# Two-layer modulated network: gated matrix mixer, latent attention, gated feed-forward

A Trainium2 kernel in Tile, and a series of changes to it. Each change is traced through the code, then its result is given.

Weights stream from DRAM through `Stream`: `_load` brings a chunk into a ring slot, `_split` turns it into high and low float32r halves, and `mm3` forms a product from three matmuls accumulated in PSUM. The ring of load slots changes along the way: from `("vt2", 0, 0)` it borrows slots of `acc`, `ar`, `ar1` and `u`, and from a `fout0` chunk it borrows `acc`, `ar1` and `junk`. Between the matmuls of the main phases, `tick` resumes generators such as `x_sums` and `ada_all`; the latter multiplies streamed `adaT` tiles by two broadcast rows `bc` to form the modulation vectors. In `w_v` seven block products built from sums of blocks replace eight, so `_sum` combines three loaded raw chunks, writing the `vt2` tile as a fourth, before they are split. Tile orders all engines from data dependences and gives tiles of one tag their slots in the order in which the code first writes them.

## The inputs

The reference program's inputs, by name, type and shape:

~~~text
x: float32 [1, 256, 1024]
c: float32 [1, 1024]
ctx: float32 [1, 256, 1024]
c_ctx: float32 [1024]
ada_w: float32 [2, 1024, 6144]
ada_b: float32 [2, 6144]
ln_g: float32 [2, 2, 1024]
ln_b: float32 [2, 2, 1024]
ffn_w_in: float32 [2, 1024, 5632]
ffn_conv_w: float32 [2, 3, 2816]
ffn_conv_b: float32 [2, 2816]
ffn_w_out: float32 [2, 2816, 1024]
m_w_up: float32 [1, 1024, 2048]
m_conv_w: float32 [1, 3, 2048]
m_conv_b: float32 [1, 2048]
m_w_qk: float32 [1, 2048, 2048]
m_w_v: float32 [1, 2048, 2048]
m_w_gates: float32 [1, 2, 2048, 8]
m_b_gates: float32 [1, 2, 8]
m_w_og: float32 [1, 1024, 2048]
m_norm_g: float32 [1, 2048]
m_w_out: float32 [1, 2048, 1024]
a_w_dq: float32 [1, 1024, 384]
a_q_norm: float32 [1, 384]
a_w_uq: float32 [1, 384, 1536]
a_w_dkv: float32 [1, 1024, 320]
a_kv_norm: float32 [1, 256]
a_w_ukv: float32 [1, 256, 2048]
a_w_out: float32 [1, 1024, 1024]
g_w_qk: float32 [0, 1024, 1024]
g_w_v: float32 [0, 1024, 1024]
g_w_r: float32 [0, 1024, 1024]
g_w_a1: float32 [0, 2, 1024, 16]
g_w_a2: float32 [0, 2, 16, 512]
g_b_a: float32 [0, 2, 512]
g_norm_g: float32 [0, 1024]
g_w_out: float32 [0, 1024, 1024]
~~~

## The kernel

This version passes the check below. Parts that the changes do not touch are left out, as marked.

~~~python
import numpy as np
from contextlib import ExitStack
import concourse.bass as bass
import concourse.tile as tile
from concourse import mybir
F32 = mybir.dt.float32
F32R = mybir.dt.float32r
I32 = mybir.dt.int32
AF = mybir.ActivationFunctionType
ALU = mybir.AluOpType
AX = mybir.AxisListType
D = 1024
SEQ = 256
CTX = 256
T = SEQ + CTX
DEPTH = 2
GRID_W = 64
EPS = 1e-6
ALPHA = float((2 * DEPTH) ** 0.25)
F = 2816
NF = F // 128
H0 = 4
H1 = 8
DN, DR, DV = 128, 64, 128
ROPE_BASE = 10000.0
NEG = -1e30
CW = 1024
NB, NRAW, NU, NS = 3, 3, 31, 15
SUMS = 5
AHEAD = 8
QA, QB, QC = 2, 4, 6
PA, PB, PC = 0, 2, 4
VE = {1: (3, 0), 2: (3, 0), 3: (3, 0)}
ADA_U, ADA_T, ADA_Q, ADA_M, ADA_F = 1, 0.8, 1.6, 0.6, 1.3
NUP = 5
GROUPS = ((0, 2), (2, 4), (4, 6), (6, 8))
LOADS = [(c[0], int(c[1])) for c in "a0 r0 r1 x0 r2 a1 r3 r4 x1 a2 x2 x3 a3".split()]
STEPS = [(c[0], int(c[1])) for c in (
    "S0 W0 A0 D3 T0 D6 M0 W1 W2 S1 00 01 W3 W4 A1 03 T1 M1 02 04 10 11 S2 A2 12 T2 M2 13 14 21 "
    "S3 20 A3 24 T3 22 23 M3 31 32 33 34 30").split()]
TAIL = {"mout": 4, "fout0": 6, "aout": 7, "fout1": 6}
WIDE = {"mout": 5, "fout0": 6, "aout": 7, "fout1": 10}
def _stat(w, m, kt0, nkt):
    k = w.shape[0] // 128
    a = w.reshape(k, 128, w.shape[1])[kt0:kt0 + nkt, :, m * 128:(m + 1) * 128]
    return a.transpose(1, 0, 2).reshape(128, nkt * 128)
def _mov(w, kt0, nkt):
    k = w.shape[0] // 128
    return w.reshape(k, 128, w.shape[1])[kt0:kt0 + nkt].transpose(1, 0, 2).reshape(128, -1)
def _plan():
    ids, order = {}, []
    def add(key, cols, wide=False):
        if key not in ids:
            ids[key] = (len(ids), cols)
        order.append((key, wide))
    for m in range(16):
# ... lines 57 to 102 left out
def _pack(i):
# ... lines 104 to 115 left out
    for key, (n, cols) in ids.items():
# ... lines 117 to 149 left out
        ws[n, :, :cols] = b
    def col(a):
        a = np.asarray(a)
        k = a.shape[-1] // 128
        a = a.reshape(a.shape[:-1] + (k, 128))
        return np.moveaxis(a, -1, 0).reshape(128, -1)
# ... lines 156 to 177 left out
    cl = np.tile(np.arange(GRID_W, dtype=np.float32), rows)
# ... lines 179 to 184 left out
    rope = np.stack([np.tile(cc, (1, H1)), np.tile(ss, (1, H1))], 0).astype(np.float32)
    tok = np.concatenate([i["ctx"][0], i["x"][0]], 0)
    tokT = np.ascontiguousarray(tok.T.reshape(8, 128, T))
    arrays = {
        "ws": ws, "sm": np.ascontiguousarray(sm), "rope": np.ascontiguousarray(rope),
        "tok": np.ascontiguousarray(tok), "tokT": tokT,
        "ada_w": np.ascontiguousarray(i["ada_w"]),
        "adaT": np.ascontiguousarray(i["ada_w"].transpose(0, 2, 1)).reshape(2, 6, 8, 128, D),
        "crow": np.stack([i["c"][0], i["c_ctx"]]),
        "ln_g": np.ascontiguousarray(i["ln_g"]).reshape(4, D),
# ... lines 195 to 197 left out
class Stream:
    def __init__(self, k, ids, order, ws):
        self.k, self.ids, self.order, self.ws = k, ids, order, ws
        self.n = len(order)
        self.nl = self.ns = self.nu = 0
        self.live, self.kept = [], []
        self.limit = self.n
        self.raw, self.hl, self.tags = {}, {}, {}
        self.nsum = 0
        keys = [x[0] for x in order]
        self.bufs = [(0, [("raw", NRAW)] * NRAW)]
        self.bufs.append((keys.index(("vt2", 0, 0)), [("acc", 2)] * 2 + [("ar", 2), ("ar", 2), ("ar1", 1)] + [("u", NU)] * 3 + self.bufs[0][1]))
        self.bufs.append((keys.index(("gates", 0, 0)), self.bufs[0][1]))
        self.bufs.append((keys.index(("fout0", 0, 8)), self.bufs[-1][1] + [("acc", 2)] * 2 + [("ar1", 1), ("junk", 1)]))
        self.bufs.append((keys.index(("aout", 0, 0)), self.bufs[-1][1] + [("ar", 2)] * 2))
    def ring(self, j):
        return [x for x in self.bufs if x[0] <= j][-1]
    def skip(self, n):
        self.nl = self.ns = self.nu = n
    def _room(self):
        if self.nl >= self.n:
            return False
        j0, ring = self.ring(self.nl)
        tag = ring[(self.nl - j0) % len(ring)][0]
        return [self.tags[j] for j in self.raw].count(tag) < [x[0] for x in ring].count(tag)
    def _load(self):
# ... lines 224 to 226 left out
        j0, ring = self.ring(j)
        tag, bufs = ring[(j - j0) % len(ring)]
        t = k.pool.tile([128, CW], F32, tag=tag, name="raw", bufs=bufs)
        if key[0] == "vt4":
            k.nc.sync.dma_start(t, k.t2d[key[1]][key[2]])
            k.nc.gpsimd.dma_start(t, self.ws[n], accum_op=ALU.add)
        elif key[0] != "vt2":
            k.nc.sync.dma_start(t[:, :cols], self.ws[n, :, :cols])
        self.raw[j] = t
        self.tags[j] = tag
        self.nl += 1
    def _sum(self, j):
        key = self.order[j][0]
        if key[0] == "vt1":
            nc = self.k.nc
            t2, b11, b22, b12 = [self.raw[i] for i in range(j - 3, j + 1)]
            nc.vector.tensor_add(b22, b22, b12)
            nc.vector.tensor_add(t2, b22, b11)
            nc.vector.tensor_add(b12, b12, b11)
    def _split(self):
        k, j = self.k, self.ns
        key, wide = self.order[j]
        cols = self.ids[key][1]
        while self.nl <= j:
            self._load()
        self.nsum = max(self.nsum, j)
        while self.nsum < min(j + SUMS, self.n):
            while self.nl <= self.nsum:
                self._load()
            self._sum(self.nsum)
            self.nsum += 1
        raw = self.raw.pop(j)
        if wide:
            h, l = [k.pool.tile([128, CW], F32R, tag="u", name="wu", bufs=NU) for _ in range(2)]
        else:
            w = k.pool.tile([128, 2, CW], F32R, tag="w", name="w", bufs=NB)
            h, l = w[:, 0], w[:, 1]
            self.live.append(j)
        src = raw[:, :cols]
        if key[0] == "gates":
            v = h[:, 0:512].rearrange("p (k x n) -> p k x n", x=2, n=16)
            src = src.rearrange("p (k n) -> p k n", n=16)
            k.nc.scalar.copy(v[:, :, 0], src)
            k.nc.vector.tensor_sub(v[:, :, 1], src, v[:, :, 0])
        else:
            k.nc.scalar.copy(h[:, :cols], src)
            if key[0] == "vt2":
                k.nc.scalar.dma_start(k.t2d[key[1]][key[2]], src)
            k.nc.vector.tensor_sub(l[:, :cols], src, h[:, :cols])
        self.hl[j] = (h, l)
        self.ns += 1
        while self._room():
            self._load()
# ... lines 280 to 291 left out
    def pump(self, limit):
        self.limit = min(limit, self.n)
        while self.ns < self.limit and (self.order[self.ns][1] or len(self.live) < NB):
            self._split()
    def unhold(self, key=None):
        self.kept = [i for i in self.kept if key is not None and self.order[i][0][0] != key]
class K:
    def __init__(self, tc, es, off, a):
        self.tc, self.nc, self.off, self.a = tc, tc.nc, off, a
        self.pool = es.enter_context(tc.tile_pool(name="sb", bufs=1))
        self.psp = es.enter_context(tc.tile_pool(name="ps", bufs=8, space=bass.MemoryType.PSUM))
        self.dr = es.enter_context(tc.tile_pool(name="dr", bufs=1, space=bass.MemoryType.DRAM))
        self.bg, self.bg2, self.acc2, self.late = [], [], 0, []
    def u(self, name="u", dt=F32R):
        return self.pool.tile([128, 2, 512], dt, tag="u", name=name, bufs=NU)
    def uf(self, name="uf"):
        return self.pool.tile([128, 1024], F32, tag="u", name=name, bufs=NU)
    def s2(self, name="s2"):
        return self.pool.tile([128, 512], F32, tag="s2", name=name, bufs=NS)
    def hf(self, name="hf"):
        return self.pool.tile([128, 2, 256], F32R, tag="s2", name=name, bufs=NS)
    def ps(self, name="ps"):
        return self.psp.tile([128, 512], F32, tag="ps", name=name)
    def tiny(self, n, name):
        return self.pool.tile([128, n], F32, tag="tiny%d" % n, name=name, bufs=6 if n < 8 else 4 if n < 16 else 2)
    def mm3(self, out, w, x, start, stop):
        mm = self.nc.tensor.matmul
        mm(out, w[0], x[0], start=start, stop=False)
        mm(out, w[0], x[1], start=False, stop=False)
        mm(out, w[1], x[0], start=False, stop=stop)
    def split(self, hi, lo, src):
        self.nc.scalar.copy(hi, src)
        self.nc.vector.tensor_sub(lo, src, hi)
    def smc(self, name):
        o, n = self.off[name]
        return self.sm[:, o:o + n]
    def step(self, q):
        if q:
            try:
                next(q[0])
            except StopIteration:
                q.pop(0)
    def tick(self, n=1, n2=0):
        for _ in range(n):
            self.step(self.bg)
        self.acc2 += n2
        while self.acc2 >= 1:
            self.step(self.bg2)
            self.acc2 -= 1
    def take_late(self):
        self.bg, self.late = self.bg + self.late, []
    def drain(self):
        while self.bg:
            self.step(self.bg)
    def setup(self):
        nc, p = self.nc, self.pool
        a = self.a
        self.sm = p.tile([128, a["sm"].shape[1]], F32, name="sm")
        nc.sync.dma_start(self.sm, a["sm"])
        b1 = self.smc("ada_b")[:, 8:16]
        nc.vector.tensor_scalar(b1, b1, 1.0, None, op0=ALU.add)
        jp = p.tile([128, 128], I32, tag="s2", name="jp", bufs=NS)
        nc.gpsimd.iota(jp, pattern=[[1, 128]], base=0, channel_multiplier=-1)
        self.ident = p.tile([128, 128], F32, name="ident")
        nc.vector.tensor_scalar(self.ident, jp, 0.0, None, op0=ALU.is_equal)
        self.mask = p.tile([128, 2, 128], F32, name="mask")
        nc.vector.tensor_scalar(self.mask[:, 0], jp, 0.0, NEG, op0=ALU.is_gt, op1=ALU.mult)
        nc.vector.tensor_scalar(self.mask[:, 1], jp, 0.0, NEG, op0=ALU.is_lt, op1=ALU.mult)
        self.k1 = p.tile([128, 1], F32, name="k1")
        nc.vector.memset(self.k1, 1.0)
        self.zero = p.tile([128, 512], F32R, tag="s2", name="zero", bufs=NS)
        nc.vector.memset(self.zero.bitcast(F32), 0.0)
        self.keps = p.tile([128, 1], F32, name="keps")
        nc.vector.memset(self.keps, EPS)
        self.cond = p.tile([128, 8, 2], F32, name="cond")
        nc.scalar.activation(self.cond.rearrange("p a b -> p (a b)"), self.smc("cond"), AF.Silu)
        self.condr = p.tile([128, 8, 4], F32R, name="condr")
        self.split(self.condr[:, :, 0:2], self.condr[:, :, 2:4], self.cond)
        self.mod0 = p.tile([128, 2, 8, 2], F32, name="mod0")
        self.modc = {(0, c): self.mod0[:, c] for c in range(2)}
        self.gd = {}
        self.adav = p.tile([128, 32], F32, name="adav")
        nc.vector.memset(self.adav, 0.0)
        for l in range(2):
            for c in (3, 4) if l == 0 else (0, 1, 3, 4):
                self.modc[l, c] = p.tile([128, 8, 2], F32, name="mod%d%d" % (l, c))
            for c in (2, 5):
                self.gd[l, c] = self.dr.tile([2, D], F32, name="gd%d%d" % (l, c))
    def ada_split(self, g):
        r = []
        for w in self.adaw.pop(g):
            hi, lo = [self.pool.tile([128, 1024], F32R, tag="u", name="adas", bufs=NU) for _ in range(2)]
            self.split(hi, lo, w)
            r.append((hi, lo))
        return r
    def ada_rows(self, g, parts):
# ... lines 388 to 392 left out
        for i, (hi, lo) in enumerate(parts):
            for kk in range(1024 // n):
                k = i * (1024 // n) + kk
                c = slice(kk * n, (kk + 1) * n)
                for x in (hi, lo):
                    nc.tensor.matmul(pr[0:4, :n], self.condr[:, k, :], x[:, c], start=k == 0 and x is hi,
                                     stop=k == 7 and x is lo)
        r = self.s2("adarow")
        nc.scalar.copy(r[0:4, :n], pr[0:4, :n])
        return r
    def ada_T(self, g, r):
        nf = GROUPS[g][1] - GROUPS[g][0]
        pt = self.ps("adat")
        for i in range(2 * nf):
            self.nc.tensor.transpose(pt[:, 4 * i:4 * i + 4], r[0:4, i * 128:(i + 1) * 128], self.ident[0:4, 0:4])
        return pt
# ... lines 409 to 417 left out
    def ada_bg(self, l, c, nconds):
        nc = self.nc
        if c in (2, 5):
            v = self.adav
            col = v[:, 0:8 * nconds].rearrange("p (j k) -> p k j", k=8)
        else:
            col = self.modc[l, c][:, :, 0:nconds]
        for k in range(8):
            w = self.art.pop(0)
            self.ar_load()
            for j in range(nconds):
                o = self.pool.tile([128, 1024], F32, tag="junk", name="junk", bufs=1)
                self.gate(col[0:1, k, j:j + 1])
                nc.vector.scalar_tensor_tensor(o, w, 1.0, self.bc[j], op0=ALU.mult, op1=ALU.mult,
                                               accum_out=col[:, k, j:j + 1])
                yield
        b = self.smc("ada_c")[:, 48 * l + 8 * c:48 * l + 8 * c + 8].unsqueeze(2).to_broadcast([128, 8, nconds])
        nc.vector.scalar_tensor_tensor(col, col, 1.0 if c in (1, 4) else 0.0, b, op0=ALU.add, op1=ALU.add)
        if c in (2, 5):
            t = self.pool.tile([128, 32], F32, tag="adat", name="adat", bufs=1)
            nc.vector.transpose(t, v)
            for q in range(4):
                nc.sync.dma_start(self.gd[l, c].rearrange("j (k q i) -> q (j k) i", q=4, i=32)[q, 0:8 * nconds],
                                  t[32 * q:32 * q + 8 * nconds])
    def gate(self, ap):
        self.nc.scalar.copy(ap, self.st.last[0:1, 0:1].bitcast(F32))
    def ar_load(self):
        if self.arq:
            l, c, k = self.arq.pop(0)
            w = self.pool.tile([128, 1024], F32, tag=("ar", "ar", "ar1")[self.nar % 3], name="ar", bufs=(2, 2, 1)[self.nar % 3])
            self.nar += 1
            self.nc.sync.dma_start(w, self.a["adaT"][l, c, k])
            self.art.append(w)
    def ada_all(self, items):
        nc = self.nc
        self.bc = []
        for j in range(2):
            r = self.pool.tile([128, 1024], F32, tag="acc", name="bc", bufs=2)
            self.gate(r[0:1, 0:1])
            nc.sync.dma_start(r, self.a["crow"][j:j + 1, :].to_broadcast([128, 1024]))
            self.bc.append(r)
        self.arq = [(l, c, k) for l, c in items for k in range(8)]
        self.art, self.nar = [], 0
        for _ in range(2):
            self.ar_load()
        for _ in range(2):
            yield
        for r in self.bc:
            nc.scalar.activation(r, r, AF.Silu)
        yield
        for l, c in items:
            yield from self.ada_bg(l, c, 2 if l == 0 or c < 2 else 1)
        self.bc = None
    def mod_tiles(self, ks):
        nc = self.nc
        sh, sc = self.modc[0, 0], self.modc[0, 1]
# ... lines 474 to 487 left out
    def h_split(self, k):
        h = self.u("hT")
        self.split(h[:, 0, :], h[:, 1, :], self.xT[k])
        self.hT.append(h)
    def start_up(self):
        nc, st = self.nc, self.st
        self.hT = []
        self.xcd = self.dr.tile([16, 128, 512], F32, name="xcd")
        self.xmd = self.dr.tile([16, 128, 512], F32, name="xmd")
        self.t2d = [[self.dr.tile([128, 1024], F32, name="t2d%d%d" % (p, j)) for j in range(4)] for p in range(2)]
        self.xA, self.x1, self.xc = {}, {}, []
        w, ps, raws = [], [], []
        src = self.a["ada_w"][0]
        self.adaw, self.xT = {}, []
        for op, g in LOADS:
            f0, f1 = GROUPS[g] if op != "r" else (0, 0)
            if op == "a":
# ... lines 505 to 507 left out
                for k in range(8):
                    if k % nk == 0:
                        t = self.uf("adaw")
                        self.adaw[g].append(t)
                    ap = bass.AP(tensor=src.tensor, offset=src.offset + k * 128 * 6 * D + f0 * 128,
                                 ap=[[6 * D, 128], [D, 2], [1, wd]])
                    c = k % nk * 2 * wd
                    nc.sync.dma_start(t[:, c:c + 2 * wd].rearrange("p (a b) -> p a b", a=2), ap)
            elif op == "x":
                for i in range(f0, f1):
                    x = self.s2("xT")
                    nc.sync.dma_start(x, self.a["tokT"][i])
                    self.xT.append(x)
            else:
                n, _ = st.ids["up", g, 0]
                r = self.pool.tile([128, 1024], F32, tag="raw" if g < 3 else "ar", name="raw0",
                                   bufs=NRAW if g < 3 else 2)
                nc.sync.dma_start(r, st.ws[n])
                raws.append(r)
        def wsplit(m):
            if m < 3:
                t = self.pool.tile([128, 2, CW], F32R, tag="w", name="w", bufs=NB)
                h, l = t[:, 0], t[:, 1]
            elif m == 3:
                h, l = [self.pool.tile([128, CW], F32R, tag="acc", name="w0", bufs=2) for _ in range(2)]
            else:
                h, l = [self.pool.tile([128, CW], F32R, tag="u", name="w0", bufs=NU) for _ in range(2)]
            self.split(h, l, raws[m])
            w.append((h, l))
            ps.append(self.ps("up"))
# ... lines 538 to 566 left out
    def conv(self, ps, w3, b, tmp, n):
        nc = self.nc
        nseg = n // 256
        nc.scalar.activation(tmp[:, :n], ps[:, :n], AF.Identity, bias=b, scale=w3[1])
        t3 = tmp[:, :n].rearrange("p (s t) -> p s t", s=nseg)
        p3 = ps[:, :n].rearrange("p (s t) -> p s t", s=nseg)
        nc.vector.scalar_tensor_tensor(t3[:, :, 1:256], p3[:, :, 0:255], w3[0], t3[:, :, 1:256],
                                       op0=ALU.mult, op1=ALU.add)
        nc.vector.scalar_tensor_tensor(t3[:, :, 0:255], p3[:, :, 1:256], w3[2], t3[:, :, 0:255],
                                       op0=ALU.mult, op1=ALU.add)
        nc.scalar.activation(tmp[:, :n], tmp[:, :n], AF.Silu)
    def up_evac(self, m, ps):
        mcw, mcb = self.smc("mcw"), self.smc("mcb")
        raw = self.s2("xr")
        self.nc.scalar.copy(raw, ps)
        j = m // 2
        if m % 2:
            xm = self.u("xm")
            self.split(xm[:, 0], xm[:, 1], ps)
            self.xA[2, j], self.xA[3, j] = xm[:, :, 0:256], xm[:, :, 256:512]
        else:
            self.x1[j] = xm = self.u("x1")
            self.split(xm[:, 0, 0:256], xm[:, 1, 0:256], ps[:, 0:256])
            self.xA[1, j] = xm[:, :, 0:256]
        self.nc.gpsimd.dma_start(self.xmd[m], raw)
        tmp = self.s2("cv")
        self.conv(ps, [mcw[:, j * 16 + m:j * 16 + m + 1] for j in range(3)], mcb[:, m:m + 1], tmp, 512)
        self.nc.gpsimd.dma_start(self.xcd[m], tmp)
    def w_up(self):
        st = self.st
        for m in range(NUP, 16):
            w = st.use(("up", m, 0))
            ps = self.ps("up")
            for k in range(8):
                c = slice(k * 128, (k + 1) * 128)
                self.mm3(ps, (w[0][:, c], w[1][:, c]), (self.hT[k][:, 0], self.hT[k][:, 1]), k == 0, k == 7)
            self.up_evac(m, ps)
            self.tick(0, ADA_U)
    def xc_load(self, k):
        x = self.s2("xcr")
        self.gate(x[0:1, 0:1])
        self.nc.scalar.dma_start(x, self.xcd[k])
        u = self.u("xc")
        self.split(u[:, 0], u[:, 1], x)
        self.xc.append(u)
    def tokmm(self, key, s, x, evac, each=None):
        st = self.st
        nk = len(x)
        pss = [self.ps("tok") for _ in range(4)]
        for c in range(nk // 2):
            w = st.use((key, s, c))
            for kk in range(2):
                k = 2 * c + kk
                for t in range(4):
                    ts = slice(t * 128, (t + 1) * 128)
                    cs = slice(kk * 512, (kk + 1) * 512)
                    self.mm3(pss[t], (x[k][:, 0, ts], x[k][:, 1, ts]), (w[0][:, cs], w[1][:, cs]),
                             k == 0, k == nk - 1)
            self.tick(1, ADA_T)
            if each is not None:
                each(s, c)
        for t in range(4):
            evac(s, t, pss[t])
    def w_og(self):
        self.od = self.dr.tile([H0, 4, 128, 512], F32, name="od")
        def evac(s, t, ps):
            o = self.s2("o")
            self.nc.scalar.activation(o, ps, AF.Sigmoid)
            self.nc.scalar.dma_start(self.od[s, t], o)
        for s in range(4):
            self.tokmm("og", s, self.hT, evac)
        self.hT = None
    def x_sums(self):
        nc = self.nc
        a, b = slice(0, 256), slice(256, 512)
        r = {}
        def load(j):
            r[j] = [self.s2("xs1"), self.s2("xs2")]
            for i in range(2):
                nc.gpsimd.dma_start(r[j][i], self.xmd[2 * j + i])
        load(0)
        load(1)
        yield
        for j in range(8):
            x1, x2 = r.pop(j)
            nc.vector.tensor_sub(x2[:, b], x1[:, b], x2[:, b])
            nc.vector.tensor_sub(x1[:, b], x1[:, a], x1[:, b])
            nc.vector.tensor_sub(x1[:, a], x2[:, b], x1[:, a])
            nc.vector.tensor_add(x2[:, a], x2[:, a], x1[:, a])
            yield
            if j < 6:
                load(j + 2)
            u = self.u("s23")
            self.split(u[:, 0], u[:, 1], x1)
            self.xA["S2", j], self.xA["S3", j] = u[:, :, a], u[:, :, b]
            u = self.x1.pop(j)
            self.split(u[:, 0, b], u[:, 1, b], x2[:, b])
            self.xA["S1", j] = u[:, :, b]
            if j % 2 == 0:
                u4 = self.u("s4")
            c = (a, b)[j % 2]
            self.split(u4[:, 0, c], u4[:, 1, c], x2[:, a])
            self.xA["S4", j] = u4[:, :, c]
            yield
    def w_v(self):
        nc, st, A = self.nc, self.st, self.xA
        self.vd = self.dr.tile([H0, 4, 128, 512], F32, name="vd")
        def prod(ps, a, w, h, j):
            for b in range(2):
                ts = slice(b * 128, (b + 1) * 128)
                cs = slice(h * 512, (h + 1) * 512)
                self.mm3(ps[b], (a[:, 0, ts], a[:, 1, ts]), (w[0][:, cs], w[1][:, cs]), j == 0, j == 7)
        def pair(name):
            return [self.ps(name) for _ in range(2)]
        def put(s, t, v):
            nc.gpsimd.dma_start(self.vd[s, t], v)
        for p in range(2):
            p6, p1, p7, p5 = [pair("tok") for _ in range(4)]
            for i in range(4):
                for name, ps, x in (("vt2", p6, "S2"), ("v11", p1, 1), ("vt3", p7, "S3"), ("vt1", p5, "S1")):
                    w = st.use((name, p, i))
                    for h in range(2):
                        prod(ps, A[x, 2 * i + h], w, h, 2 * i + h)
                    self.tick(1)
                    if p == 1 and i and name in ("v11", "vt1"):
                        self.xc_load(len(self.xc))
            u1, u3, u4 = [], [], []
            for b in range(2):
                u = self.s2("u1")
                nc.scalar.copy(u, p1[b])
                u1.append(u)
                u = self.s2("u2")
# ... lines 699 to 704 left out
            for b in range(2):
# ... lines 706 to 708 left out
                put(2 * p + 1, 2 + b, v)
            p2, p4, p3 = pair("tok"), pair("tok"), pair("tok")
            for i in range(4):
                for name, ps, x in (("v21", p2, 2), ("vt4", p4, 3), ("v22", p3, "S4")):
                    w = st.use((name, p, i))
                    for h in range(2):
                        prod(ps, A[x, 2 * i + h], w, h, 2 * i + h)
                    self.tick(1)
                    if p == 1 and len(self.xc) < 16:
                        self.xc_load(len(self.xc))
            for b in range(2):
                nc.vector.tensor_tensor(u1[b], p2[b], u1[b], op=ALU.add)
                put(2 * p, b, u1[b])
            for b in range(2):
                nc.vector.tensor_tensor(u3[b], p4[b], u3[b], op=ALU.add)
                put(2 * p, 2 + b, u3[b])
            for b in range(2):
                nc.vector.tensor_tensor(u4[b], p3[b], u4[b], op=ALU.add)
                put(2 * p + 1, b, u4[b])
        self.xA = None
    def gates(self):
        gp = self.ps("gates")
        w = self.st.use(("gates", 0, 0))[0]
        for k in range(16):
            for x in range(2):
                self.nc.tensor.matmul(gp[0:32], w[:, k * 32:(k + 1) * 32], self.xc[k][:, x],
                                      start=k == 0 and x == 0, stop=k == 15 and x == 1)
        return gp
    def gate_chain(self, gp):
# ... lines 738 to 740 left out
        R = slice(0, 64)
        sel = self.pool.tile([32, 128], F32R, tag="s2", name="sel", bufs=NS)
# ... lines 743 to 779 left out
        self.ad = self.dr.tile([2, 4, 512], F32, name="ad")
# ... lines 781 to 790 left out
        self.gcol = self.pool.tile([128, 2, 4, 64], F32, tag="s2", name="gcol", bufs=NS)
        nc.vector.tensor_copy(self.gcol.rearrange("p a b c -> p (a b c)"), pt)
        yield
    def w_qk(self, h, nt, early=None):
        self.qk = getattr(self, "qk", {})
        for j in range(4):
# ... lines 797 to 810 left out
    def s_mm(self, h):
# ... lines 812 to 827 left out
        S = []
# ... lines 829 to 833 left out
    def head(self, h, S, big=False):
# ... lines 835 to 845 left out
        P = []
        for g in range(3):
            jbs = [0, 1] if g == 0 else [g + 1]
            if big:
                w = self.uf("W")
                W = [w[:, 0:512], w[:, 512:1024]]
            else:
                W = [self.s2("W0"), self.s2("W1")]
# ... lines 854 to 883 left out
            R = self.tiny(4, "R")
# ... lines 885 to 925 left out
    def v_steps(self, h):
        nc = self.nc
        self.vh, self.oh = [], []
        for s in range(4):
            if s % 2 == 0:
                r = self.uf("vr")
            c = slice((s % 2) * 512, (s % 2 + 1) * 512)
            nc.gpsimd.dma_start(r[:, c], self.vd[h, s])
            u = self.u("v")
            self.split(u[:, 0], u[:, 1], r[:, c])
            self.vh.append(u)
            yield
        for s in range(4):
            if s % 2 == 0:
                o = self.uf("oh")
            c = slice((s % 2) * 512, (s % 2 + 1) * 512)
            nc.gpsimd.dma_start(o[:, c], self.od[h, s])
            self.oh.append(o[:, c])
            yield
    def av(self, h):
        nc = self.nc
        PT, v = self.PT, self.vh
        ts = []
        for t in range(4):
            ps = self.ps("av")
            if t < 2:
                blocks = [(PT[0], s, s) for s in range(2)]
            else:
                blocks = [(PT[1], s, s) for s in range(2)] + [(PT[2], s, s + 2) for s in range(2)]
            for n, (u, i, s) in enumerate(blocks):
                c = slice(i * 256 + (t % 2) * 128, i * 256 + (t % 2) * 128 + 128)
                self.mm3(ps, (u[:, 0, c], u[:, 1, c]), (v[s][:, 0], v[s][:, 1]), n == 0, n == len(blocks) - 1)
            ts.append(ps)
        for t in range(4):
            nc.vector.tensor_tensor(self.oh[t], ts[t], self.oh[t], op=ALU.mult)
        r = self.oh
        self.PT = self.vh = self.oh = None
        return r
    def post(self, h, tt):
        nc = self.nc
        ss = self.tiny(4, "ss")
        jk = self.s2("jk")
        for t in range(4):
            nc.scalar.activation(jk, tt[t], AF.Square, accum_out=ss[:, t:t + 1])
        nc.scalar.activation(ss, ss, AF.Sqrt, bias=self.keps, scale=1.0 / 512.0)
        nc.vector.reciprocal(ss, ss)
        for t in range(4):
            nc.vector.tensor_scalar(tt[t], tt[t], ss[:, t:t + 1], None, op0=ALU.mult)
        yield
        g = self.smc("mng")
        for e in range(4):
            pt = self.ps("hnT")
            for t in range(4):
                nc.tensor.transpose(pt[:, t * 128:(t + 1) * 128], tt[t][:, e * 128:(e + 1) * 128], self.ident)
            k = h * 4 + e
            u = self.u("hn")
            nc.scalar.activation(u[:, 0], pt, AF.Copy, scale=g[:, k:k + 1])
            nc.vector.scalar_tensor_tensor(u[:, 1], pt, g[:, k:k + 1], u[:, 0], op0=ALU.mult, op1=ALU.subtract)
            self.hn[k] = u
            if e % 2:
                yield
    def bcast(self, row, name):
        ts = []
        for h in range(2):
            t = self.s2(name)
            self.nc.gpsimd.dma_start(t, row[:, h * 512:(h + 1) * 512].to_broadcast([128, 512]))
            ts.append(t)
        return ts
    def ln_rows(self, pss, xres, gate, fin=None):
        nc = self.nc
        self.zs = zs = []
# ... lines 997 to 1037 left out
    def ln_mod_cols(self, ln, l, c, cond):
        nc = self.nc
        A = self.tiny(8, "lnA")
        B = self.tiny(8, "lnB")
# ... lines 1042 to 1073 left out
    def ln_x(self, ln, zs, dst):
# ... lines 1075 to 1078 left out
        for t in range(2):
            for h in range(2):
# ... lines 1081 to 1084 left out
                yield
    def outmm(self, key, ks, act, pss, toks, nk, nt, last=False, n2=0):
        def mms(k, w, t, ps, cs):
            hi, lo = act(k)
            ts = slice(toks + t * 128, toks + (t + 1) * 128)
            self.mm3(ps, (hi[:, ts], lo[:, ts]), (w[0][:, cs], w[1][:, cs]), k == 0, k == nk - 1)
        ks = list(ks)
        tail = ks[-TAIL[key]:] if last else []
        for k in ks[:len(ks) - len(tail)]:
            w = self.st.use((key, 0, k))
            for t in range(2):
                for ps, cs in pss[t]:
                    mms(k, w, t, ps, cs)
            self.tick(nt, n2)
        if tail:
            ws = [self.st.use((key, 0, k), hold=True) for k in tail]
            for t in range(2):
                for ps, cs in pss[t]:
                    for k, w in zip(tail, ws):
                        mms(k, w, t, ps, cs)
            self.st.unhold(key)
            self.tick(nt)
    def acc4(self, fine=False):
        r = []
        for t in range(2):
            cuts = (0, 512, 768, 1024) if fine and t else (0, 512, 1024)
            r.append([(self.ps("y")[:, 0:b - a], slice(a, b)) for a, b in zip(cuts, cuts[1:])])
        return r
    def res_load(self, src, t0):
        xs = []
        for t in range(2):
            hs = []
            for h in range(2):
                x = self.s2("xres")
                self.nc.gpsimd.dma_start(x, src[t0 + t][:, h * 512:(h + 1) * 512])
                hs.append(x)
            xs.append(hs)
        return xs
    def ffn_half(self, ps, w, hT, g):
        gs = slice(g * 256, (g + 1) * 256)
        for k in range(8):
            c = slice(k * 128, (k + 1) * 128)
            hi, lo = hT(k)
            self.mm3(ps[:, gs], (w[0][:, c], w[1][:, c]), (hi[:, gs], lo[:, gs]), k == 0, k == 7)
# ... lines 1129 to 1136 left out
    def ffn_in(self, l, hT, n, nt, pre=()):
# ... lines 1138 to 1142 left out
        for p in range(NF):
            pss = []
            for j in range(2):
                if pre:
                    w, ps = pre.pop(0)
                    self.ffn_half(ps, w, hT, 1)
                    if not pre:
# ... lines 1150 to 1152 left out
                    ps = self.ps("fin")
                    for k in range(8):
                        c = slice(k * 128, (k + 1) * 128)
                        hi, lo = hT(k)
                        self.mm3(ps[:, :n], (w[0][:, c], w[1][:, c]), (hi, lo), k == 0, k == 7)
                pss.append(ps)
                self.tick(nt, ADA_F if p else 0)
            tmp = self.s2("fg")
            self.conv(pss[0], [cw[:, j * NF + p:j * NF + p + 1] for j in range(3)], cb[:, p:p + 1], tmp, n)
            nc.vector.tensor_tensor(tmp[:, :n], tmp[:, :n], pss[1][:, :n], op=ALU.mult)
            a = self.u("act")
            nc.scalar.copy(a[:, 0, :n], tmp[:, :n])
            nc.vector.tensor_sub(a[:, 1, :n], tmp[:, :n], a[:, 0, :n])
            acts.append(a)
# ... lines 1167 to 1174 left out
    def rope_rows(self, out, src, t, n):
        nc = self.nc
        r = self.s2("rp")
        cc, ss = self.ropet[t]
        v = lambda ap: ap.rearrange("p (g two f) -> p g two f", two=2, f=16)
        nc.vector.tensor_tensor(v(r[:, :n]), v(src)[:, :, ::-1, :], v(ss[:, :n]), op=ALU.mult)
        nc.vector.tensor_tensor(out, src, cc[:, :n], op=ALU.mult)
# ... lines 1182 to 1224 left out
    def ukn(self, g):
        cs = slice(g * 256, (g + 1) * 256)
        for h in range(H1):
# ... lines 1228 to 1235 left out
            u = self.kn[h]
            self.split(u[:, 0, cs], u[:, 1, cs], ps[:, hs])
    def uv(self, g):
        for t in (2 * g, 2 * g + 1):
            ts = slice(t * 128, (t + 1) * 128)
            for h in range(2):
# ... lines 1242 to 1246 left out
                u = self.u("v1")
                self.split(u[:, 0], u[:, 1], ps)
                self.v1.append(u)
    def mla_ctx(self, hc):
        self.wd = [self.st.use(("dkv", 0, c), hold=True) for c in range(3)]
        self.ckT = [self.u("ckT0"), self.u("ckT1")]
        self.krT = self.u("krT")
        self.nc.vector.memset(self.krT[64:128, 1].bitcast(F32), 0.0)
        self.dkv_T(self.dkv_rows(self.dkv_mm(hc, self.wd), 0), 0)
    def rope_load(self):
        self.ropet = []
        for t in range(2):
            r = self.pool.tile([128, 2, 512], F32, tag="ar", name="rope", bufs=2)
            self.nc.sync.dma_start(r, self.a["rope"][:, t * 128:(t + 1) * 128, :].rearrange("a p f -> p a f"))
            self.ropet.append((r[:, 0], r[:, 1]))
    def mla_kv(self):
        st = self.st
        self.wk = [st.use(("ukn", 0, c)) for c in range(2)]
        self.wv = [st.use(("uv", 0, c)) for c in range(2)]
        self.kn = [self.u("kn") for _ in range(H1)]
        self.v1 = []
    def mla(self, hl):
        nc, st = self.nc, self.st
        st.limit = [x[0] for x in st.order].index(("aout", 0, 0))
        rows = self.dkv_rows(self.dkv_mm(hl, self.wd), 2)
        self.wd = None
        st.unhold("dkv")
        self.tick()
        pss = [self.ps("dq0"), self.ps("dq1")]
        for c in range(4):
            w = st.use(("dq", 0, c))
            self.tick()
            for kk in range(2):
                k = 2 * c + kk
# ... lines 1281 to 1319 left out
        for t in range(2):
            r = self.s2("qr")
            self.rope_rows(r, pss[t], t, 512)
            u = self.pool.tile([128, H1, 2, 64], F32R, tag="u", name="qrs", bufs=NU)
# ... lines 1324 to 1345 left out
        def rotary(i):
# ... lines 1347 to 1351 left out
            u = self.pool.tile([128, 512], F32R, tag="s2", name="qrT", bufs=NS)
# ... lines 1353 to 1355 left out
        def scores(h):
            Ps = []
            for t in range(2):
# ... lines 1359 to 1365 left out
                P = self.s2("P1")
# ... lines 1367 to 1372 left out
        def trans(h, Ps):
            PT = []
# ... lines 1375 to 1402 left out
        for h in range(H1 + 1):
            if 1 <= h < H1:
                st.pump(ao + h)
            if h >= 2:
                PTs[h - 2] = trans(h - 2, Ps.pop(h - 2))
            if h < H1:
                Ps[h] = scores(h)
            if h < 6 and h % 2 == 1:
                rotary(h // 2 + 1)
            if h < 2:
                queries(h + 2)
            if h >= 2:
                attend(h - 2, PTs.pop(h - 2))
        yield oT
        attend(H1 - 1, trans(H1 - 1, Ps.pop(H1 - 1)))
        st.limit = st.n
        self.krT = self.kn = self.v1 = None
        yield oT
def build(tc, off, a, out):
    es = ExitStack()
    with es:
        k = K(tc, es, off, a)
        nc = k.nc
        ids, order = _plan()
        k.st = st = Stream(k, ids, order, a["ws"])
        k.setup()
        st.skip(NUP)
        k.start_up()
        k.bg2.append(k.ada_all(((0, 2),)))
        k.w_up()
        k.bg = [k.x_sums()]
        k.w_og()
        while k.bg2:
            k.step(k.bg2)
        k.w_v()
        k.drain()
        k.bg2.append(k.ada_all(((0, 3), (0, 4), (0, 5), (1, 0), (1, 1), (1, 2), (1, 3), (1, 4), (1, 5))))
        gp = k.gates()
        S = None
        tt = None
        k.hn = {}
        for h in range(H0):
            gens = []
# ... lines 1446 to 1456 left out
            S = k.s_mm(h)
        k.xc = None
        hn = lambda i: (k.hn[i][:, 0], k.hn[i][:, 1])
        pc = k.acc4()
        k.bg = [k.head(3, S, True), k.post(2, tt)]
        vs = k.v_steps(3)
        for i in range(8):
            k.outmm("mout", range(i, i + 1), hn, pc, 0, 16, 2, n2=ADA_M)
            next(vs, None)
        k.drain()
        tt = k.av(3)
        k.bg = [k.post(3, tt)]
        k.outmm("mout", range(8, 12), hn, pc, 0, 16, 1, n2=ADA_M)
        k.drain()
        tokr = a["tok"].rearrange("(t p) d -> t p d", p=128)
        xr = k.res_load(tokr, 0)
        gate = k.bcast(k.gd[0, 2][1:2, :], "gate")
        k.outmm("mout", range(12, 16), hn, pc, 0, 16, 1, n2=ADA_M)
        x1d = k.dr.tile([4, 128, D], F32, name="x1d")
        gb = {}
        h0 = [k.u("h0") for _ in range(8)]
        def after0(pss, xr, gate, g, ln, l, c, dst, xdst):
            cond = 1 - g
            A, B = k.ln_mod_cols(ln, l, c, cond)
            yield from k.ln_rows(pss, xr, gate)
            zs = k.zs
            yield from k.ln_T(zs, A, B, dst, g == 1)
            if xdst is not None:
                k.late.append(k.ln_x(ln, zs, xdst))
        k.bg = [after0(pc, xr, gate, 0, 0, 0, 3, lambda i: (h0[i][:, 0, 0:256], h0[i][:, 1, 0:256]),
                       [x1d[0], x1d[1]])]
        pl = k.acc4()
        xr = k.res_load(tokr, 2)
        gate = k.bcast(k.gd[0, 2][0:1, :], "gate")
        k.outmm("mout", range(6), hn, pl, 256, 16, 1, n2=ADA_M)
        k.outmm("mout", range(6, 16 - TAIL["mout"]), hn, pl, 256, 16, 1)
        k.drain()
        k.outmm("mout", range(16 - TAIL["mout"], 16), hn, pl, 256, 16, 1, True)
        k.hn = {}
        h0f = lambda i: (h0[i][:, 0], h0[i][:, 1])
        pre = k.ffn_pre(0, h0f)
        k.bg = [after0(pl, xr, gate, 1, 0, 0, 3, lambda i: (h0[i][:, 0, 256:512], h0[i][:, 1, 256:512]),
                       [x1d[2], x1d[3]])]
        k.drain()
# ... lines 1501 to 1506 left out
        act = lambda i: (acts[i][:, 0], acts[i][:, 1])
        pc = k.acc4()
        xr = k.res_load(x1d, 0)
        gate = k.bcast(k.gd[0, 5][1:2, :], "gate")
        k.outmm("fout0", range(NF), act, pc, 0, NF, 1)
        hcu = [k.u("hc") for _ in range(4)]
        hc = lambda i: tuple(hcu[i // 2][:, n, (i % 2) * 256:(i % 2 + 1) * 256] for n in range(2))
        k.bg = [after0(pc, xr, gate, 0, 1, 1, 0, hc, None)]
        pl = k.acc4()
        xr = k.res_load(x1d, 2)
        gate = k.bcast(k.gd[0, 5][0:1, :], "gate")
        k.outmm("fout0", range(NF - TAIL["fout0"]), act, pl, 256, NF, 1)
        k.drain()
        kv0 = [x[0] for x in order].index(("ukn", 0, 0))
# ... lines 1521 to 1528 left out
        x2d = k.dr.tile([2, 128, D], F32, name="x2d")
# ... lines 1530 to 1557 left out
        x3d = k.dr.tile([2, 128, D], F32, name="x3d")
# ... lines 1559 to 1580 left out
def kernel(**inputs):
# ... lines 1582 to 1587 left out
    for n, v in arrays.items():
        feeds["in_" + n] = v
        aps[n] = nc.dram_tensor("in_" + n, v.shape, mybir.dt.from_np(v.dtype), kind="ExternalInput").ap()
    out = nc.dram_tensor("out_0_dram", (SEQ, D), F32, kind="ExternalOutput").ap()
# ... lines 1592 to 1596 left out
~~~

## The check

Each version is built for the chip and then run in the instruction-level simulator with its race detector on. The run must end, and the outputs must be finite and agree with the reference within bounds. A version can fail by a data race (a PSUM bank conflict among them), a semaphore race, a deadlock, NaN or inf, wrong values, a read of memory that it has not written, or a refusal by the build. The simulator fills memory that was never written with NaN and refuses most reads of bytes that still belong to an earlier tile. Tile gives a tile its slot at its first write; tiles of one tag take their slots in the order in which the code first writes them, while other ready work may be reordered; a deadlock over slots is found when the kernel is built.

## Change 1, to the kernel above

~~~diff
--- before.py
+++ after.py
@@ -238,11 +238,11 @@
     def _sum(self, j):
         key = self.order[j][0]
         if key[0] == "vt1":
-            nc = self.k.nc
+            nc, pin = self.k.nc, self.k.tc.keep_in_program_order
             t2, b11, b22, b12 = [self.raw[i] for i in range(j - 3, j + 1)]
-            nc.vector.tensor_add(b22, b22, b12)
-            nc.vector.tensor_add(t2, b22, b11)
-            nc.vector.tensor_add(b12, b12, b11)
+            pin(nc.vector.tensor_add(b22, b22, b12))
+            pin(nc.vector.tensor_add(t2, b22, b11))
+            pin(nc.vector.tensor_add(b12, b12, b11))
     def _split(self):
         k, j = self.k, self.ns
         key, wide = self.order[j]
@@ -495,7 +495,7 @@
         self.xcd = self.dr.tile([16, 128, 512], F32, name="xcd")
         self.xmd = self.dr.tile([16, 128, 512], F32, name="xmd")
         self.t2d = [[self.dr.tile([128, 1024], F32, name="t2d%d%d" % (p, j)) for j in range(4)] for p in range(2)]
-        self.xA, self.x1, self.xc = {}, {}, []
+        self.xA, self.x1, self.xc, self.xcr = {}, {}, [], []
         w, ps, raws = [], [], []
         src = self.a["ada_w"][0]
         self.adaw, self.xT = {}, []
@@ -601,11 +601,9 @@
                 c = slice(k * 128, (k + 1) * 128)
                 self.mm3(ps, (w[0][:, c], w[1][:, c]), (self.hT[k][:, 0], self.hT[k][:, 1]), k == 0, k == 7)
             self.up_evac(m, ps)
-            self.tick(0, ADA_U)
     def xc_load(self, k):
         x = self.s2("xcr")
-        self.gate(x[0:1, 0:1])
-        self.nc.scalar.dma_start(x, self.xcd[k])
+        self.nc.gpsimd.dma_start(x, self.xcd[k])
         u = self.u("xc")
         self.split(u[:, 0], u[:, 1], x)
         self.xc.append(u)
@@ -632,7 +630,7 @@
         def evac(s, t, ps):
             o = self.s2("o")
             self.nc.scalar.activation(o, ps, AF.Sigmoid)
-            self.nc.scalar.dma_start(self.od[s, t], o)
+            self.nc.gpsimd.dma_start(self.od[s, t], o)
         for s in range(4):
             self.tokmm("og", s, self.hT, evac)
         self.hT = None
@@ -645,7 +643,6 @@
             for i in range(2):
                 nc.gpsimd.dma_start(r[j][i], self.xmd[2 * j + i])
         load(0)
-        load(1)
         yield
         for j in range(8):
             x1, x2 = r.pop(j)
@@ -654,8 +651,8 @@
             nc.vector.tensor_sub(x1[:, a], x2[:, b], x1[:, a])
             nc.vector.tensor_add(x2[:, a], x2[:, a], x1[:, a])
             yield
-            if j < 6:
-                load(j + 2)
+            if j < 7:
+                load(j + 1)
             u = self.u("s23")
             self.split(u[:, 0], u[:, 1], x1)
             self.xA["S2", j], self.xA["S3", j] = u[:, :, a], u[:, :, b]
@@ -688,8 +685,8 @@
                     for h in range(2):
                         prod(ps, A[x, 2 * i + h], w, h, 2 * i + h)
                     self.tick(1)
-                    if p == 1 and i and name in ("v11", "vt1"):
-                        self.xc_load(len(self.xc))
+                    if p == 1 and (name == "vt1" or i and name == "v11"):
+                        self.xc_load(len(self.xc) + len(self.xcr))
             u1, u3, u4 = [], [], []
             for b in range(2):
                 u = self.s2("u1")
@@ -715,7 +712,7 @@
                         prod(ps, A[x, 2 * i + h], w, h, 2 * i + h)
                     self.tick(1)
                     if p == 1 and len(self.xc) < 16:
-                        self.xc_load(len(self.xc))
+                        self.xc_load(len(self.xc) + len(self.xcr))
             for b in range(2):
                 nc.vector.tensor_tensor(u1[b], p2[b], u1[b], op=ALU.add)
                 put(2 * p, b, u1[b])
~~~

The change pins the `_sum` adds in program order, drops the `w_up` ticks, ungates `xc_load`, moves its loads and the `od` stores to gpsimd, and shortens `x_sums` prefetch. Two things are to be checked: whether `ada_all` takes its last `ar` tile before the `vt2` ring's loads claim `acc` and `ar`, and whether the earlier `xc_load` calls find `u` slots that preceding matmuls free.

For `((0, 2),)`, `ada_all` makes two loads at resumption 1, the third at 4, then one every second resumption, the eighth at 14. Loads five, seven and eight use tag `ar`. With the `w_up` ticks gone, only `w_og` advances it before the closing `while k.bg2` loop, 0.8 per chunk.

The split of `("og", 2, 3)` loads through `("og", 3, 3)` by `SUMS`; `_room` then admits eight more: `vt2`, `v11` in `acc`, `vt3`, `vt1` in `ar`, one in `ar1`, three in `u`. With three live chunks this falls in the use of `("og", 2, 1)`, after nine ticks: 7.2, seven resumptions, four loads. `v11` needs an `acc` slot, but two `bc` tiles hold both until the last product. That product needs the remaining loads, and the fifth waits for `ar`, both slots held by `vt3` and `vt1`. Those stay until `_sum` adds `v11`. The circle is closed.

The first `xc_load` now follows `vt1` at `p == 1`, `i == 0`. Two `s23` and two `x1` tiles have had their last matmul there, four `u` slots for one call, so that place holds.

Verdict: it deadlocks.

Result: the version deadlocked.

~~~text
DeadlockException: Deadlock detected!
Tile raw_1486 (needed by I-1487, InstDMACopy from kernel.py::234) is waiting for a slot of tag 'acc' of pool 'sb' (bufs=2); all of that tag's slots are held by bc_1159, bc_1162.
Tile ar_1527 (needed by I-1528, InstDMACopy from kernel.py::449) is waiting for a slot of tag 'ar' (without tag= or offset=, a tile's tag is its name) of pool 'sb' (bufs=2); all of that tag's slots are held by raw_1488, raw_1490.
Tile raw_1492 (needed by I-1861, InstTensorTensor from kernel.py::244) is waiting for a slot of tag 'ar1' of pool 'sb' (bufs=1); all of that tag's slots are held by ar_1662.
[cut]
~~~

## Change 2, to the kernel above

This one passes the check and is taken as given; a later change starts from it.

~~~diff
--- before.py
+++ after.py
@@ -31,7 +31,7 @@
 QA, QB, QC = 2, 4, 6
 PA, PB, PC = 0, 2, 4
 VE = {1: (3, 0), 2: (3, 0), 3: (3, 0)}
-ADA_U, ADA_T, ADA_Q, ADA_M, ADA_F = 1, 0.8, 1.6, 0.6, 1.3
+ADA_T, ADA_Q, ADA_M, ADA_F = 1.75, 1.6, 0.6, 1.3
 NUP = 5
 GROUPS = ((0, 2), (2, 4), (4, 6), (6, 8))
 LOADS = [(c[0], int(c[1])) for c in "a0 r0 r1 x0 r2 a1 r3 r4 x1 a2 x2 x3 a3".split()]
@@ -601,7 +601,6 @@
                 c = slice(k * 128, (k + 1) * 128)
                 self.mm3(ps, (w[0][:, c], w[1][:, c]), (self.hT[k][:, 0], self.hT[k][:, 1]), k == 0, k == 7)
             self.up_evac(m, ps)
-            self.tick(0, ADA_U)
     def xc_load(self, k):
         x = self.s2("xcr")
         self.gate(x[0:1, 0:1])
@@ -1428,8 +1427,8 @@
         k.setup()
         st.skip(NUP)
         k.start_up()
+        k.w_up()
         k.bg2.append(k.ada_all(((0, 2),)))
-        k.w_up()
         k.bg = [k.x_sums()]
         k.w_og()
         while k.bg2:
@@ -1461,17 +1460,17 @@
         k.bg = [k.head(3, S, True), k.post(2, tt)]
         vs = k.v_steps(3)
         for i in range(8):
-            k.outmm("mout", range(i, i + 1), hn, pc, 0, 16, 2, n2=ADA_M)
+            k.outmm("mout", range(i, i + 1), hn, pc, 0, 16, 2)
             next(vs, None)
         k.drain()
         tt = k.av(3)
         k.bg = [k.post(3, tt)]
-        k.outmm("mout", range(8, 12), hn, pc, 0, 16, 1, n2=ADA_M)
+        k.outmm("mout", range(8, 12), hn, pc, 0, 16, 1)
         k.drain()
         tokr = a["tok"].rearrange("(t p) d -> t p d", p=128)
         xr = k.res_load(tokr, 0)
         gate = k.bcast(k.gd[0, 2][1:2, :], "gate")
-        k.outmm("mout", range(12, 16), hn, pc, 0, 16, 1, n2=ADA_M)
+        k.outmm("mout", range(12, 16), hn, pc, 0, 16, 1)
         x1d = k.dr.tile([4, 128, D], F32, name="x1d")
         gb = {}
         h0 = [k.u("h0") for _ in range(8)]
@@ -1488,8 +1487,7 @@
         pl = k.acc4()
         xr = k.res_load(tokr, 2)
         gate = k.bcast(k.gd[0, 2][0:1, :], "gate")
-        k.outmm("mout", range(6), hn, pl, 256, 16, 1, n2=ADA_M)
-        k.outmm("mout", range(6, 16 - TAIL["mout"]), hn, pl, 256, 16, 1)
+        k.outmm("mout", range(16 - TAIL["mout"]), hn, pl, 256, 16, 1)
         k.drain()
         k.outmm("mout", range(16 - TAIL["mout"], 16), hn, pl, 256, 16, 1, True)
         k.hn = {}
~~~

## Change 3, to the kernel above

~~~diff
--- before.py
+++ after.py
@@ -31,7 +31,7 @@
 QA, QB, QC = 2, 4, 6
 PA, PB, PC = 0, 2, 4
 VE = {1: (3, 0), 2: (3, 0), 3: (3, 0)}
-ADA_U, ADA_T, ADA_Q, ADA_M, ADA_F = 1, 0.8, 1.6, 0.6, 1.3
+ADA_T, ADA_Q, ADA_M, ADA_F = 1.25, 1.6, 0.6, 1.3
 NUP = 5
 GROUPS = ((0, 2), (2, 4), (4, 6), (6, 8))
 LOADS = [(c[0], int(c[1])) for c in "a0 r0 r1 x0 r2 a1 r3 r4 x1 a2 x2 x3 a3".split()]
@@ -208,7 +208,7 @@
         self.bufs = [(0, [("raw", NRAW)] * NRAW)]
         self.bufs.append((keys.index(("vt2", 0, 0)), [("acc", 2)] * 2 + [("ar", 2), ("ar", 2), ("ar1", 1)] + [("u", NU)] * 3 + self.bufs[0][1]))
         self.bufs.append((keys.index(("gates", 0, 0)), self.bufs[0][1]))
-        self.bufs.append((keys.index(("fout0", 0, 8)), self.bufs[-1][1] + [("acc", 2)] * 2 + [("ar1", 1), ("junk", 1)]))
+        self.bufs.append((keys.index(("fout0", 0, 0)), self.bufs[-1][1] + [("acc", 2)] * 2 + [("ar1", 1), ("junk", 1)]))
         self.bufs.append((keys.index(("aout", 0, 0)), self.bufs[-1][1] + [("ar", 2)] * 2))
     def ring(self, j):
         return [x for x in self.bufs if x[0] <= j][-1]
@@ -460,7 +460,7 @@
         self.art, self.nar = [], 0
         for _ in range(2):
             self.ar_load()
-        for _ in range(2):
+        for _ in range(3):
             yield
         for r in self.bc:
             nc.scalar.activation(r, r, AF.Silu)
@@ -601,7 +601,6 @@
                 c = slice(k * 128, (k + 1) * 128)
                 self.mm3(ps, (w[0][:, c], w[1][:, c]), (self.hT[k][:, 0], self.hT[k][:, 1]), k == 0, k == 7)
             self.up_evac(m, ps)
-            self.tick(0, ADA_U)
     def xc_load(self, k):
         x = self.s2("xcr")
         self.gate(x[0:1, 0:1])
@@ -1428,8 +1427,8 @@
         k.setup()
         st.skip(NUP)
         k.start_up()
+        k.w_up()
         k.bg2.append(k.ada_all(((0, 2),)))
-        k.w_up()
         k.bg = [k.x_sums()]
         k.w_og()
         while k.bg2:
~~~

The change starts the first `ada_all` after `w_up` at `ADA_T` 1.25, adds one yield before its Silu, and lets the enlarged ring begin at `fout0` chunk 0. Two things are to be checked: whether the first `ada_all` makes its last `ar` load before the `vt2` ring claims those slots, and whether the second finishes before the `fout0` ring claims `acc`, `ar1` and `junk`.

The extra yield puts the third `ar` load at resumption 5 and one more at every second resumption: the sixth at 11, the seventh at 13, the eighth at 15. The last two use tag `ar`. No tick precedes `w_og`, which adds 1.25 per chunk.

The split of `("og", 2, 3)` loads through `("og", 3, 3)` by `SUMS`, and `_room` then admits `vt2` and `v11` in `acc`, `vt3` and `vt1` in `ar`, and four more. With three live chunks this happens in the use of `("og", 2, 1)`, after nine ticks: 11.25, eleven resumptions, six loads. That chunk's own matmuls follow eleven ticks, only thirteen resumptions. `v11` waits for `acc`, where both slots hold `bc` until the last product. That product waits for the seventh and eighth loads, these for the two `ar` slots of `vt3` and `vt1`, and those for `_sum`, which reads `v11`. Nothing in the circle can move.

The second `ada_all` is appended after `w_v`, and the `fout0` ring follows it. The first `v11` never gets its slot, and later takers of `acc` come behind it, so that place is never reached.

Verdict: it deadlocks.

Result: the version deadlocked.

~~~text
DeadlockException: Deadlock detected!
Tile raw_1503 (needed by I-1504, InstDMACopy from kernel.py::234) is waiting for a slot of tag 'acc' of pool 'sb' (bufs=2); all of that tag's slots are held by bc_1130, bc_1133.
Tile ar_1586 (needed by I-1587, InstDMACopy from kernel.py::449) is waiting for a slot of tag 'ar' (without tag= or offset=, a tile's tag is its name) of pool 'sb' (bufs=2); all of that tag's slots are held by raw_1505, raw_1507.
Tile raw_1884 (needed by I-1885, InstDMACopy from kernel.py::234) is waiting for a slot of tag 'ar1' of pool 'sb' (bufs=1); all of that tag's slots are held by raw_1509.
[cut]
~~~

## Change 4, on top of change 2

~~~diff
--- before.py
+++ after.py
@@ -31,7 +31,7 @@
 QA, QB, QC = 2, 4, 6
 PA, PB, PC = 0, 2, 4
 VE = {1: (3, 0), 2: (3, 0), 3: (3, 0)}
-ADA_T, ADA_Q, ADA_M, ADA_F = 1.75, 1.6, 0.6, 1.3
+ADA_U, ADA_T, ADA_Q, ADA_M, ADA_F = 1, 0.8, 1.6, 0.6, 1.3
 NUP = 5
 GROUPS = ((0, 2), (2, 4), (4, 6), (6, 8))
 LOADS = [(c[0], int(c[1])) for c in "a0 r0 r1 x0 r2 a1 r3 r4 x1 a2 x2 x3 a3".split()]
@@ -238,11 +238,11 @@
     def _sum(self, j):
         key = self.order[j][0]
         if key[0] == "vt1":
-            nc = self.k.nc
+            nc, pin = self.k.nc, self.k.tc.keep_in_program_order
             t2, b11, b22, b12 = [self.raw[i] for i in range(j - 3, j + 1)]
-            nc.vector.tensor_add(b22, b22, b12)
-            nc.vector.tensor_add(t2, b22, b11)
-            nc.vector.tensor_add(b12, b12, b11)
+            pin(nc.vector.tensor_add(b22, b22, b12))
+            pin(nc.vector.tensor_add(t2, b22, b11))
+            pin(nc.vector.tensor_add(b12, b12, b11))
     def _split(self):
         k, j = self.k, self.ns
         key, wide = self.order[j]
@@ -495,7 +495,7 @@
         self.xcd = self.dr.tile([16, 128, 512], F32, name="xcd")
         self.xmd = self.dr.tile([16, 128, 512], F32, name="xmd")
         self.t2d = [[self.dr.tile([128, 1024], F32, name="t2d%d%d" % (p, j)) for j in range(4)] for p in range(2)]
-        self.xA, self.x1, self.xc = {}, {}, []
+        self.xA, self.x1, self.xc, self.xcr = {}, {}, [], []
         w, ps, raws = [], [], []
         src = self.a["ada_w"][0]
         self.adaw, self.xT = {}, []
@@ -601,13 +601,19 @@
                 c = slice(k * 128, (k + 1) * 128)
                 self.mm3(ps, (w[0][:, c], w[1][:, c]), (self.hT[k][:, 0], self.hT[k][:, 1]), k == 0, k == 7)
             self.up_evac(m, ps)
+            self.tick(0, ADA_U)
     def xc_load(self, k):
-        x = self.s2("xcr")
-        self.gate(x[0:1, 0:1])
-        self.nc.scalar.dma_start(x, self.xcd[k])
-        u = self.u("xc")
-        self.split(u[:, 0], u[:, 1], x)
-        self.xc.append(u)
+        pin = self.tc.keep_in_program_order
+        if k < 16:
+            x = self.s2("xcr")
+            pin(self.nc.scalar.dma_start(x, self.xcd[k]))
+            self.xcr.append(x)
+        if len(self.xcr) > 3 or k >= 16:
+            x = self.xcr.pop(0)
+            u = self.u("xc")
+            pin(self.nc.scalar.copy(u[:, 0], x))
+            self.nc.vector.tensor_sub(u[:, 1], x, u[:, 0])
+            self.xc.append(u)
     def tokmm(self, key, s, x, evac, each=None):
         st = self.st
         nk = len(x)
@@ -687,8 +693,8 @@
                     for h in range(2):
                         prod(ps, A[x, 2 * i + h], w, h, 2 * i + h)
                     self.tick(1)
-                    if p == 1 and i and name in ("v11", "vt1"):
-                        self.xc_load(len(self.xc))
+                    if p == 1 and (name == "vt1" or i and name == "v11"):
+                        self.xc_load(len(self.xc) + len(self.xcr))
             u1, u3, u4 = [], [], []
             for b in range(2):
                 u = self.s2("u1")
@@ -714,7 +720,7 @@
                         prod(ps, A[x, 2 * i + h], w, h, 2 * i + h)
                     self.tick(1)
                     if p == 1 and len(self.xc) < 16:
-                        self.xc_load(len(self.xc))
+                        self.xc_load(len(self.xc) + len(self.xcr))
             for b in range(2):
                 nc.vector.tensor_tensor(u1[b], p2[b], u1[b], op=ALU.add)
                 put(2 * p, b, u1[b])
@@ -1427,8 +1433,8 @@
         k.setup()
         st.skip(NUP)
         k.start_up()
+        k.bg2.append(k.ada_all(((0, 2),)))
         k.w_up()
-        k.bg2.append(k.ada_all(((0, 2),)))
         k.bg = [k.x_sums()]
         k.w_og()
         while k.bg2:
~~~

The change restores the `w_up` ticks and old rates, pins the `_sum` adds, and splits `xc_load` into an ungated pinned load and a later pinned copy through `xcr`. Two things are to be checked: whether the pinned scalar and vector instructions can always get their `s2`, `u` and ring slots without a cycle, and whether the calls in `w_v` leave all sixteen `xc` tiles before `gates`.

The first `ada_all` makes its eighth `ar` load at resumption 14 and its last `bc` read at 19. `w_up` gives eleven resumptions. The split of `("og", 2, 3)`, which claims the `vt2` ring, follows nine ticks of 0.8: eighteen, so every `ar` load is coded earlier. The first pinned `_sum`, in the split of `("og", 3, 3)`, follows thirteen: 21, past the last `bc` read. The second `vt2` tile takes `ar1` after the sixth `ar_load` tile, whose products are coded by then; later ones reuse slots of an eleven-entry ring whose earlier holders were already split.

At most four `xcr` tiles wait among 15 `s2` slots, beside six of `u1`, `u3`, `u4`. Each `i` of the first `p == 1` loop ends the reads of two `s23` and two `x1` tiles, sixteen `u` slots in all; the first pinned copy comes after eight. Every pinned write finds its slot's last reader coded before it, so no cycle forms.

That loop calls `xc_load` 4 + 3 = 7 times: seven loads, four copies. The next loop has twelve calls: nine load and copy, three with `k >= 16` only copy. 4 + 9 + 3 = 16 tiles reach `gates`.

Verdict: it passes the check.

Result: the version passed the check.

## Change 5, to the kernel above

~~~diff
--- before.py
+++ after.py
@@ -31,7 +31,7 @@
 QA, QB, QC = 2, 4, 6
 PA, PB, PC = 0, 2, 4
 VE = {1: (3, 0), 2: (3, 0), 3: (3, 0)}
-ADA_U, ADA_T, ADA_Q, ADA_M, ADA_F = 1, 0.8, 1.6, 0.6, 1.3
+ADA_T, ADA_Q, ADA_M, ADA_F = 1.25, 1.6, 0.6, 1.3
 NUP = 5
 GROUPS = ((0, 2), (2, 4), (4, 6), (6, 8))
 LOADS = [(c[0], int(c[1])) for c in "a0 r0 r1 x0 r2 a1 r3 r4 x1 a2 x2 x3 a3".split()]
@@ -208,7 +208,7 @@
         self.bufs = [(0, [("raw", NRAW)] * NRAW)]
         self.bufs.append((keys.index(("vt2", 0, 0)), [("acc", 2)] * 2 + [("ar", 2), ("ar", 2), ("ar1", 1)] + [("u", NU)] * 3 + self.bufs[0][1]))
         self.bufs.append((keys.index(("gates", 0, 0)), self.bufs[0][1]))
-        self.bufs.append((keys.index(("fout0", 0, 8)), self.bufs[-1][1] + [("acc", 2)] * 2 + [("ar1", 1), ("junk", 1)]))
+        self.bufs.append((keys.index(("fout0", 0, 0)), self.bufs[-1][1] + [("acc", 2)] * 2 + [("ar1", 1), ("junk", 1)]))
         self.bufs.append((keys.index(("aout", 0, 0)), self.bufs[-1][1] + [("ar", 2)] * 2))
     def ring(self, j):
         return [x for x in self.bufs if x[0] <= j][-1]
@@ -601,7 +601,6 @@
                 c = slice(k * 128, (k + 1) * 128)
                 self.mm3(ps, (w[0][:, c], w[1][:, c]), (self.hT[k][:, 0], self.hT[k][:, 1]), k == 0, k == 7)
             self.up_evac(m, ps)
-            self.tick(0, ADA_U)
     def xc_load(self, k):
         x = self.s2("xcr")
         self.gate(x[0:1, 0:1])
@@ -1428,8 +1427,8 @@
         k.setup()
         st.skip(NUP)
         k.start_up()
+        k.w_up()
         k.bg2.append(k.ada_all(((0, 2),)))
-        k.w_up()
         k.bg = [k.x_sums()]
         k.w_og()
         while k.bg2:
~~~

The change starts the first `ada_all` after `w_up`, sets `ADA_T` to 1.25, and moves the start of the enlarged weight ring from `fout0` chunk 8 to chunk 0. Two things are to be checked: whether the second `ada_all` finishes before that ring claims `acc`, `ar1` and `junk`, and whether the first makes its last `ar` load before the `vt2` ring claims `acc` and `ar`.

The moved ring lists three `raw`, two `acc`, one `ar1` and one `junk`, so `fout0` chunk 3 is its first taker of `acc`. The second `ada_all` is appended after `w_v`, and its `bc` tiles follow the `w_v` chunks in `acc` order. This place lies behind the other.

The first `ada_all` loads twice at resumption 1, then at 4, 6, 8, 10, 12 and 14; the loads at 12 and 14 use tag `ar`. The split of `("og", 2, 3)` loads through `("og", 3, 3)`, and `_room` then admits `vt2`, `v11` in `acc`, `vt3`, `vt1` in `ar`, and four more. With three live chunks it falls in the use of `("og", 2, 1)`: nine ticks of 1.25, eleven resumptions, six loads. Even that chunk's own eleven ticks give thirteen.

The circle follows. `v11` waits for an `acc` slot, both held by `bc`. `bc` waits for the last product, which needs loads seven and eight. They wait for the two `ar` slots of `vt3` and `vt1`. Those wait for the `_sum` adds, which read `v11`.

Verdict: it deadlocks.

Result: the version deadlocked.

~~~text
DeadlockException: Deadlock detected!
Tile raw_1506 (needed by I-1507, InstDMACopy from kernel.py::234) is waiting for a slot of tag 'acc' of pool 'sb' (bufs=2); all of that tag's slots are held by bc_1130, bc_1133.
Tile ar_1547 (needed by I-1548, InstDMACopy from kernel.py::449) is waiting for a slot of tag 'ar' (without tag= or offset=, a tile's tag is its name) of pool 'sb' (bufs=2); all of that tag's slots are held by raw_1508, raw_1510.
Tile raw_1884 (needed by I-1885, InstDMACopy from kernel.py::234) is waiting for a slot of tag 'ar1' of pool 'sb' (bufs=1); all of that tag's slots are held by raw_1512.
[cut]
~~~
